# A change to a kernel

A Trainium2 kernel in raw Bass. Each change is traced through the code before it is run; then its result is given, and at the end why.

## The inputs

From the reference program:

~~~python
D_MODEL = 1024
BATCH = 1
SEQ = 1024
DEPTH = 1
DEC_BATCH = 1
DEC_SEQ = 64
PAST_LEN = 1024
CHUNK = 64
Q_BLOCK = 128
H_A = 8
DH_A = 64
H_B = 4
DH_B = 64
DV_B = 2 * DH_B
W_A = H_A * DH_A
W_B = H_B * DV_B
D_FF = 2816
CONV_W = 3
EPS = 1e-6
LAYER_IDX = 1
LAMBDA_INIT = 0.8 - 0.6 * math.exp(-0.3 * (LAYER_IDX - 1))
ALIBI_SLOPES = np.array([2.0 ** (-8.0 * (i + 1) / H_B) for i in range(H_B)], dtype=np.float32)
SPLIT_POINTS = [W_A, 2 * W_A, 3 * W_A, 3 * W_A + H_A,
                3 * W_A + H_A + W_B, 3 * W_A + H_A + 2 * W_B, 3 * W_A + H_A + 3 * W_B,
                3 * W_A + H_A + 3 * W_B + D_MODEL]
N_IN = 3 * W_A + H_A + 3 * W_B + 2 * D_MODEL
kernel_name = 'hybrid_fox_diff_convffn_stream_step'
_drawn_inputs = setup_inputs
def setup_inputs(seed: int = 0) -> dict:
    key = jax.random.key(seed)
    keys = jax.random.split(key, 28)
    def n(i, shape, scale):
        return scale * jax.random.normal(keys[i], shape, jnp.float32)
    return {
        'x_prompt': n(0, (BATCH, SEQ, D_MODEL), 1.0),
        'x_sample': n(1, (DEC_BATCH, DEC_SEQ, D_MODEL), 1.0),
        'cache_a_k': n(2, (DEC_BATCH, PAST_LEN, H_A, DH_A), 1.0),
        'cache_a_v': n(3, (DEC_BATCH, PAST_LEN, H_A, DH_A), 1.0),
        'cache_a_logf': jax.nn.log_sigmoid(2.0 + n(4, (DEC_BATCH, PAST_LEN, H_A), 1.0)),
        'cache_b_k': n(5, (DEC_BATCH, PAST_LEN, H_B, 2, DH_B), 1.0),
        'cache_b_v': n(6, (DEC_BATCH, PAST_LEN, H_B, DV_B), 1.0),
        'state_ffn_conv': n(7, (DEC_BATCH, CONV_W - 1, 2 * D_FF), 1.0),
        'g_attn': 1.0 + n(8, (D_MODEL,), 0.1),
        'w_in': n(9, (D_MODEL, N_IN), D_MODEL ** -0.5),
        'b_f': 2.0 + n(10, (H_A,), 0.5),
        'qn_a': 1.0 + n(11, (DH_A,), 0.1),
        'kn_a': 1.0 + n(12, (DH_A,), 0.1),
        'qn_b': 1.0 + n(13, (DH_B,), 0.1),
        'kn_b': 1.0 + n(14, (DH_B,), 0.1),
        'lambda_q1': n(15, (DH_B,), 0.1),
        'lambda_k1': n(16, (DH_B,), 0.1),
        'lambda_q2': n(17, (DH_B,), 0.1),
        'lambda_k2': n(18, (DH_B,), 0.1),
        'subln_b': 1.0 + n(19, (DV_B,), 0.1),
        'w_oa': n(20, (W_A, D_MODEL), W_A ** -0.5),
        'w_ob': n(21, (W_B, D_MODEL), W_B ** -0.5),
        'w_out': n(22, (D_MODEL, D_MODEL), D_MODEL ** -0.5),
        'g_ffn': 1.0 + n(23, (D_MODEL,), 0.1),
        'w_up': n(24, (D_MODEL, 2 * D_FF), D_MODEL ** -0.5),
        'conv_w': n(25, (CONV_W, 2 * D_FF), CONV_W ** -0.5),
        'conv_b': n(26, (2 * D_FF,), 0.01),
        'w_down': n(27, (D_FF, D_MODEL), D_FF ** -0.5),
    }
def setup_inputs(seed=0):
    import zlib
    import numpy as np
    out = dict(_drawn_inputs(seed))
    spreads = {}
    factors = {'cache_a_logf': 4.407, 'qn_a': 3.28, 'lambda_k2': 4.028, 'conv_b': 8.0}
    for name, (base, spread) in spreads.items():
        noise = np.random.default_rng([zlib.crc32(name.encode()), seed]).standard_normal(out[name].shape)
        drawn = base * np.exp(spread * noise) if base else spread * noise
        out[name] = __import__('jax').numpy.asarray(drawn.astype(out[name].dtype))
    for name, factor in factors.items():
        out[name] = (out[name] * factor).astype(out[name].dtype)
    return out
~~~

## The kernel

This version passes the check below. Parts that the changes do not touch are left out, as marked.

~~~python
import math
from contextlib import ExitStack
import concourse.bass as bass
from concourse import mybir
F32 = mybir.dt.float32
F32R = mybir.dt.float32r
F16 = mybir.dt.float16
BF16 = mybir.dt.bfloat16
I32 = mybir.dt.int32
ALU = mybir.AluOpType
ACT = mybir.ActivationFunctionType
AX = mybir.AxisListType.X
P = 128
D = 1024
T_P = 1024
T_S = 64
T = T_P + T_S
PAST = 1024
KB = D // P
# ... lines 20 to 26 left out
LAMBDA_INIT = 0.8 - 0.6 * math.exp(-0.3 * (1 - 1))
# ... lines 28 to 32 left out
CHUNKS = [(0, 364), (364, 364), (728, 360)]
# ... lines 34 to 39 left out
GROUPS = [8, 7, 7]
PASSES = [(0, 0), (0, 1), (1, 0)]
# ... lines 42 to 52 left out
def unit_plan(kind, nxt):
# ... lines 54 to 68 left out
    later = {"VS0": [("VB",)], "CS0": [("VCL",)], **({"V2": [("VA",)], "VT2": [("RD",)], "G02": [("SCALE",)]} if nxt else {})}
    for a, b in WEIGHTS_AFTER[nxt].items():
        then[a] = then.get(a, []) + [("H", b)]
        later[a] = later.get(a, []) + [("L", b)]
# ... lines 73 to 187 left out
def build(nc, ins, outs):
# ... lines 189 to 218 left out
    sub_g = small[:, 5:6]
# ... lines 220 to 239 left out
    peak_b = sb("peak_b", [P, 4], BF16)
    f_scl = sb("f_scl", [P, 32])
    f_top, f_scale, f_next, f_inv = (f_scl[:, 2 * i:2 * i + 2] for i in range(4))
    x_top, x_scale, x_inv = (f_scl[:, 8 + i:9 + i] for i in range(3))
# ... lines 244 to 252 left out
    psS = pb("psS", [P, 3 * 512])
    psT = pb("psT", [P, 2 * 512])
# ... lines 255 to 257 left out
    ring_d = [banks[0], banks[1], psO]
# ... lines 259 to 279 left out
    rows = sb1("rows", [44, 8, P])
# ... lines 281 to 320 left out
    wraw3 = [sb3(f"wraw3_{s}", [P, KB, P]) for s in range(2)]
    wsp3 = [[sb3(f"w3_{'hl'[h]}{s}", [P, KB, P], F32R) for h in range(2)] for s in range(2)]
    w_f = [[sb3(f"wf_{'hl'[h]}{s}", [P, KB, P], F16)[:] for h in range(2)] for s in range(2)]
# ... lines 324 to 339 left out
    sq4s = [[sb4(f"sq4_{'hl'[h]}{i}", [P, T], F32R) for h in range(2)] for i in range(2)]
    sums_out = [psT[:, 0:CHUNKS[0][1]], psT[:, 512:512 + CHUNKS[1][1]], psO[:, 0:CHUNKS[2][1]]]
    s4.close()
    s3m.close()
    TU = T + 4
    s5 = ExitStack()
    sb5, _ = alloc(s5)
    x2s = [sb5(f"x2_{'hl'[h]}", [P, KB, T], F16) for h in range(2)]
    ub = [sb5(f"u{i}", [P, NT * P + 8]) for i in range(2)]
    ct = [sb5(f"ct{i}", [P, TU - 2]) for i in range(2)]
# ... lines 350 to 356 stand in the diff
    y_tm = [u[:, 0:NT * P].rearrange("p (t c) -> p t c", c=P) for u in ub]
    s5.close()
# ... lines 359 to 370 stand in the diff
        if isinstance(value, int) and value <= 0:
            return
        e.wait_ge(S[name], value)
    def hold(e, name, value, own):
        if isinstance(value, int) and value <= 0:
# ... lines 376 to 383 left out
    J1 = {n: i + 1 for i, n in enumerate(JOBS1)}
# ... lines 385 to 420 left out
    def _(sp):
# ... lines 422 to 494 left out
        base, f0 = 8, 0
        up = w_up.rearrange("(k p) (h j c) -> j h p k c", p=P, c=P, h=2)
        dn = w_down.rearrange("(k p) (i s c) -> i s p k c", p=P, c=P, s=2)
        for ng in GROUPS:
# ... lines 499 to 626 left out
    def _(pe):
        def mm(out, w, x, first, last, **kw):
            return pe.matmul(out, w, x, start=first, stop=last, **kw)
        def split_product(out, ws, xs, kblocks, tok, lo=0, hi=None):
            steps = [(k, ab) for k in kblocks for ab in PASSES]
            for i in range(lo, len(steps) if hi is None else hi):
                k, (a, b) = steps[i]
                r = mm(out, ws[a][:, k, :], xs[b][:, k, tok], i == 0, i == len(steps) - 1)
            return r
# ... lines 636 to 639 left out
        def proj(bank, block_no, slot, c, lo, hi):
            if c == 0 and lo == 0:
                pe.wait_ge(S["wl_d"], block_no)
            c0, m = CHUNKS[c]
# ... lines 644 to 649 left out
        def job(name, n, idx, base_of, U=None, lo=0, hi=None):
# ... lines 651 to 667 left out
            elif kind in ("SQ", "SK"):
# ... lines 669 to 671 left out
                c0, m = CHUNKS[c]
# ... lines 673 to 818 left out
                        pe.sem_inc(S["hold_pe"], 1)
# ... lines 820 to 867 left out
        def merge(i):
            for s in range(2):
                n3 = i * 2 + s
                pe.wait_ge(S["w3l"], n3 + 1)
# ... lines 872 to 897 left out
        def spread_peaks(out, n, number):
            pe.wait_ge(S["fp_d"], number)
            mm(out, ones_b[:], peak_b[:, n:n + 1], True, True).then_inc(S["fp_f"], 1)
        for fb in range(KB):
            pe.wait_ge(S["w3l"], KB + fb + 1)
            for c, (c0, m) in enumerate(CHUNKS):
                j = 3 * fb + c
                if fb >= 6 and c == 2:
                    pe.wait_ge(S["onb"], 1)
                    spread_peaks(psS[:, fb - 6:fb - 5], fb - 6, fb - 5)
                wait(pe, "x1_d", j - 1)
                split_product(banks[j % 2][:, 0:m], wsp3[fb % 2], ms, range(KB), slice(c0, c0 + m)).then_inc(S["wo_f"], 1)
            if fb >= 1:
                sums4(fb - 1)
        pe.wait_ge(S["x1_d"], 3 * KB)
        spread_peaks(psS[:, 2:3], 2, 3)
# ... lines 914 to 928 stand in the diff
                for k in range(KB):
                    pe.wait_ge(S["x2l"], k + 1)
                    for c, (c0, m) in enumerate(CHUNKS):
                        r = split_product(ring_u[c][:, 0:m], w_f[0], x2s, range(KB), slice(c0, c0 + m), 3 * k, 3 * k + 3)
                        if k == KB - 1:
                            r.then_inc(S["up_f"], 1)
                    if k == 4:
# ... lines 936 to 950 stand in the diff
                for s in range(2):
                    pe.wait_ge(S["w3l"], i * 2 + (blk + s + 1))
# ... lines 953 to 962 stand in the diff
                                         edges[:, 2 * x:2 * x + 2, :].rearrange("p r b -> p (r b)"),
# ... lines 964 to 971 stand in the diff
                        for part, out in enumerate((psT[:, 0:512], psT[:, 512:1024], psS[:, 0:512])):
                            x = 3 * s + part
                            pe.wait_ge(S["yT_free"], i * 6 + (x + 1))
                            if part == 0:
                                pe.wait_ge(S["dn_free"], i * 6 + (24 * gi + 3 * s + 6))
                            for j, t in enumerate(TGROUPS[part]):
                                n = T_S if t == 8 else P
# ... lines 979 to 991 stand in the diff
        def copy(out, in_, **kw):
            return act.activation(out, in_, ACT.Copy, **kw)
        act.wait_ge(S["idt"], 2)
        copy(ident_r[:], ident[:]).then_inc(S["idr"], 1)
        act.wait_ge(S["msk"], 2)
        copy(mask_r[:], maskf[:]).then_inc(S["idr"], 1)
        def w_high(slot, home, batch, sem_name=None, value=None):
# ... lines 999 to 1001 left out
            copy(wsp[slot][0][:], wraw[home], scale=w_scale[:, home:home + 1]).then_inc(S["wh_d"], 1)
        def evacuate(name, n, idx, base_of, U=None):
# ... lines 1004 to 1010 left out
            if kind in ("F", "Q", "K", "V", "G0", "G1"):
                c0, m = CHUNKS[c]
# ... lines 1013 to 1031 left out
            elif kind in ("SQ", "SK"):
                c0, m = CHUNKS[c]
# ... lines 1034 to 1050 left out
            elif kind in ("VS", "CS"):
                if U is not None:
                    act.wait_ge(S["vb_d" if kind == "CS" else "cb2_d"], U.u + 1)
# ... lines 1054 to 1188 left out
        def body(U):
            u = U.u
            for it in U.plan:
# ... lines 1192 to 1217 left out
                elif it[0] == "SQO":
# ... lines 1219 to 1221 left out
                    if g == 1:
                        act.wait_ge(S["iv_d"], u + 1)
# ... lines 1224 to 1239 left out
                elif it[0] == "OFIN" and U.kind == "B":
                    act.wait_ge(S["ssq_d"], u - 3)
                    act.activation(rsub, sumsq, ACT.Sqrt, bias=eps_t, scale=1.0 / P).then_inc(S["rs_d"], 1)
# ... lines 1243 to 1252 left out
        def w3_high(s, loaded, sem_name, value):
            act.wait_ge(S[f"w3_s{s}"], loaded)
            wait(act, sem_name, value)
            copy(wsp3[s][0][:], wraw3[s][:]).then_inc(S["w3h"], 1)
        def out_high(k):
            copy(os_[0][:, k, :], o_raw[k]).then_inc(S["oh_d"], 1)
# ... lines 1259 to 1268 left out
        def merge(i):
            for s in range(2):
                for c, (c0, m) in enumerate(CHUNKS):
                    j, x = i * 6 + (3 * s + c), (3 * s + c) % 2
                    act.wait_ge(S["mg_d"], j + 1)
                    if isinstance(i, int) and j == 0:
                        act.wait_ge(S["ol_d"], UNITS)
                    copy(ms[0][:, i * 2 + s, c0:c0 + m], mt[x][0][:, 0:m], scale=0.5).then_inc(S["m_h"], 1)
                w3_high(s, (i * 32 + 64) if (isinstance(i, int) and i < 3) or not isinstance(i, int) else 144,
                        "mg_f", i * 6 + (3 * s + 3))
        merge(0)
        with act.Fori(1, 3) as i:
# ... lines 1281 to 1283 left out
        copy(ones_r[:], ones4[:]).then_inc(S["ones_d"], 1)
        def square4(fb):
            act.wait_ge(S["x1_d"], 3 * fb + 3)
            wait(act, "ms4_f", fb - 1)
            act.activation(sq4[fb % 2][:], x1[:, fb, :], ACT.Square).then_inc(S["sq4_d"], 1)
            act.wait_ge(S["sq4_d"], fb + 1)
# ... lines 1290 to 1295 stand in the diff
            if fb < 6:
                w3_high(fb % 2, 128 + 16 * (fb // 2 + 2), "wo_f", 3 * fb + 3)
            else:
                act.wait_ge(S["wo_f"], 3 * fb + 3)
                act.wait_ge(S["fs_d"], 3 * (fb - 5))
# ... lines 1301 to 1303 left out
        for k in range(KB):
            copy(x2s[0][:, k, :], x1[:, k, :], scale=x_gain[:, k:k + 1]).then_inc(S["x2h"], 1)
# ... lines 1306 to 1308 left out
        for c, (c0, n) in enumerate(CHUNKS):
            act.activation(rstd4[:, c0:c0 + n], sums_out[c], ACT.Sqrt, bias=eps_t).then_inc(S["sqrt4"], 1)
        act.sem_inc(S["yT_free"], 3)
        act.wait_ge(S["pads"], 4)
        pair, f0 = 8, 0
        state = cstate.rearrange("p (r b) -> p b r", r=2)
        for gi, ng in enumerate(GROUPS):
            if gi:
                act.wait_ge(S["dn_f"], 24 * gi)
            def pair_of(i, more):
                for h in range(2):
                    act.wait_ge(S["u_free"], i * 2 + (2 * f0 + h + 1))
                    copy(ub[h][:, T_P + 2:T_P + 4], state[:, i + (f0 + FB * h), :]).then_inc(S["state_d"], 1)
                    act.wait_ge(S["state_d"], i * 2 + (2 * f0 + h + 1))
                    act.wait_ge(S["up_free"], i * 6 + (6 * f0 + 3 * h + 9))
                    act.wait_ge(S["gl_free"], i + (f0 + 1))
                    b = i + (f0 + FB * h)
                    act.activation(ct[h][:], ub[h][:, 2:TU], ACT.Identity, scale=taps[2][:, bass.ds(b, 1)],
                                   bias=cbias[:, bass.ds(b, 1)]).then_inc(S["ct_a"], 1)
                    if h == 1 and not more:
# ... lines 1329 to 1345 stand in the diff
            pair += ng
            f0 += ng
            final = gi == len(GROUPS) - 1
            if final:
                for x in range(2):
                    act.wait_ge(S["edgeT_f"], x + 1)
                    copy(edge_rows[:, x, :], psT[0:4 * FB, 512 * x:512 * x + P]).then_inc(S["edgeT_e"], 1)
            def down(i):
                for s in range(2):
# ... lines 1355 to 1365 stand in the diff
                            act.wait_ge(S["yT_f"], i * 6 + (3 * s + part + 1))
                            bank = (psT[:, 0:512], psT[:, 512:1024], psS[:, 0:512])[part]
                            whole = 3 if part < 2 else 2
                            r = copy(y_tm[s][:, 3 * part:3 * part + whole, :],
                                     bank[:, 0:whole * P].rearrange("p (t c) -> p t c", c=P))
                            if part == 2:
                                r = copy(y_tm[s][0:T_S, 8, :], bank[0:T_S, 2 * P:3 * P])
                            r.then_inc(S["yT_free"], 1)
            if final:
                down(0)
                with act.Fori(1, 3) as i:
                    down(i)
                down(3)
            else:
                with act.Fori(0, 3) as i:
                    down(i)
                down(3)
            pair += 4
    @block.vector
    def _(dve):
# ... lines 1386 to 1390 left out
        def high_of(t):
            return t.bitcast(F32)
        def rest(out, in_, high):
            return dve.tensor_tensor(out, in_, high_of(high), ALU.subtract)
        def scaled_rest(out, in_, scale, high):
            return dve.scalar_tensor_tensor(out, in_, scale, high, ALU.mult, ALU.subtract)
        dve.memset(one_t, 1.0)
        dve.memset(ones_b[:], 1.0).then_inc(S["onb"], 1)
        def w_low(slot, home, number):
            dve.wait_ge(S["wh_d"], number)
            scaled_rest(wsp[slot][1][:], wraw[home], w_scale[:, home:home + 1], wsp[slot][0][:]).then_inc(S["wl_d"], 1)
        def w_peak(home, loaded):
            dve.wait_ge(S[f"wraw_s{home}"], loaded * 16)
            dve.tensor_reduce(out=peak_w[:, home:home + 1], in_=wraw[home].rearrange("p k c -> p (k c)"), axis=AX,
                              op=ALU.max, apply_absolute_value=True).then_inc(S["wa_d"], 1)
        def power_of(top, scale, inverse, found, steps, before, headroom):
            dve.tensor_scalar(top, found, 2.0 ** -100, None, ALU.max).then_inc(S[steps], 1)
            dve.wait_ge(S[steps], before + 1)
            dve.tensor_scalar(top.bitcast(I32), top.bitcast(I32), EXPONENT, None, ALU.bitwise_and).then_inc(S[steps], 1)
            dve.wait_ge(S[steps], before + 2)
            dve.tensor_scalar(inverse.bitcast(I32), top.bitcast(I32), float(-headroom * ONE_EXP), None, ALU.add)
            dve.tensor_scalar(scale.bitcast(I32), top.bitcast(I32), -1.0, float((254 + headroom) * ONE_EXP),
                              ALU.mult, ALU.add).then_inc(S[steps], 1)
            dve.wait_ge(S[steps], before + 3)
        def w_power(number, found, batch, more):
            lo, hi = batch
            dve.wait_ge(S["wp_f"], number)
            power_of(w_top[:, lo:hi], w_scale[:, lo:hi], w_inv[:, lo:hi], found[:, 0:hi - lo], "ws_d", number * 4 - 4, 14)
            dve.tensor_tensor(w_inv[:, lo:hi], w_inv[:, lo:hi], more, ALU.mult).then_inc(S["ws_d"], 1)
# ... lines 1420 to 1424 left out
        dve.tensor_copy(w_more[:, 0:5], w_inv[:, 5:6].broadcast_to([P, 5])).then_inc(S["gs_d"], 1)
# ... lines 1426 to 1437 left out
        def x_low(t):
# ... lines 1439 to 1442 left out
            scaled_rest(low, src, 1.0, high).then_inc(S["xl_s"], 1)
# ... lines 1444 to 1465 left out
        w_peak(PROLOGUE_BLOCKS["K"][2], 1)
        x_low(8)
        w_peak(PROLOGUE_BLOCKS["V"][2], 1)
# ... lines 1469 to 1475 stand in the diff
        dve.tensor_reduce(out=lamt[:, 128:130], in_=lamt[:, 0:128].rearrange("p (a d) -> p a d", a=2),
                          axis=AX, op=ALU.add).then_inc(S["lam_v"], 1)
        def invert_roots(U=None):
# ... lines 1479 to 1486 left out
        def split_qkv(U=None, parts=(0, 1, 2)):
            n = 0 if U is None else U.u * 3 + 3
            for part in parts:
                dve.wait_ge(S["sph_d"], n + part + 1)
                if part == 2:
                    scaled_rest(v_hl[:, 0:8, 1, :], v_tm[:, 0:8, :], v_scale, v_hl[:, 0:8, 0, :]).then_inc(S["spl_d"], 1)
                else:
                    low, whole, high = ((qs[1][:], zq[:], qs[0][:]), (ks[1][:], zk[:], ks[0][:]))[part]
                    rest(low, whole, high).then_inc(S["spl_d"], 1)
        def scale_of(found, scale, inverse, n0, p_inverse):
            top = scl[:, 1:2]
            for n, step in enumerate((
# ... lines 1499 to 1502 left out
                step().then_inc(S["scd"], 1)
                dve.wait_ge(S["scd"], n0 + n + 1)
            dve.tensor_scalar(scale.bitcast(I32), top.bitcast(I32), -1.0, float(268 * ONE_EXP), ALU.mult, ALU.add)
            return dve.tensor_scalar(inverse, inverse, p_inverse, None, ALU.mult).then_inc(S[found], 1)
        def peak_of_v(U=None):
            dve.wait_ge(S["pj_d"], J1["V2"] if U is None else U.j0 + U.job["V2"])
            dve.tensor_reduce(out=v_peak, in_=zv[:, 0:T_P], axis=AX, op=ALU.max,
                              apply_absolute_value=True).then_inc(S["va_d"], 1)
        def scale_v(U=None):
            dve.wait_ge(S["pj_d"], J1["VS0"] if U is None else U.j0 + U.job["VS0"])
            to_b = U is not None and U.next_kind == "B"
            scale_of("vb_d", v_scale, v_inv, 0 if U is None else U.u * 8 + 8, p_inv_b if to_b else 1.0 / P_SCALE)
        def cached_k_low(n, bank, c):
            dve.wait_ge(S["pj_d"], n)
            rest(kcs[1][:, 512 * c:512 * c + 512], bank[:], kcs[0][:, 512 * c:512 * c + 512]).then_inc(S["kcl_d"], 1)
        LINKS = 13
        for it in PROLOGUE_PLAN:
            if isinstance(it, str):
                if it[:2] == "KC":
                    cached_k_low(J1[it], bank_of(J1[it], None), int(it[2]))
            elif it[0] == "FORGET":
                dve.wait_ge(S["lam_a"], 1)
                link(dve.tensor_tensor(neg_lam, lamt[:, 131:132], lamt[:, 130:131], ALU.subtract))
                link(dve.tensor_scalar(neg_lam, neg_lam, -LAMBDA_INIT, None, ALU.add))
                link(dve.tensor_scalar(p_scale_b, neg_lam, -1.0, None, ALU.mult))
                link(dve.tensor_tensor(p_scale_b, p_scale_b, neg_lam, ALU.max))
                link(dve.tensor_scalar(p_scale_b, p_scale_b, float(T), 1.0, ALU.mult, ALU.add))
# ... lines 1530 to 1536 stand in the diff
                dve.tensor_tensor(logf[:], fz[:], fa[:], ALU.subtract).then_inc(S["lf_d"], 1)
                dve.wait_ge(S["lf_d"], 1)
                dve.wait_ge(S["pool1"], 1)
                dve.wait_ge(S["clT_e"], 1)
                dve.tensor_tensor_scan(csum[:, 0, 0:T_P], fones[:, 0:T_P], logf[:, 0:T_P], 0.0,
                                       ALU.mult, ALU.add).then_inc(S["csum_d"], 1)
                dve.tensor_tensor_scan(csum[:, 1, 0:PAST], fones[:, 0:PAST], clog[:], 0.0,
                                       ALU.mult, ALU.add).then_inc(S["csum_d"], 1)
                dve.wait_ge(S["csum_d"], 2)
                dve.tensor_tensor_scan(csum[:, 1, PAST:T], fones[:, PAST:T], logf[:, T_P:T],
                                       csum[:, 1, PAST - 1:PAST], ALU.mult, ALU.add).then_inc(S["csum_d"], 1)
# ... lines 1548 to 1556 left out
            elif it[0] == "X":
                k = it[1]
                if k % 2:
                    dve.wait_ge(S["xT_f"], k + 1)
                    dve.tensor_copy(xT[:, k, 0:T_P], psT[:])
                    dve.tensor_copy(xT[:, k, T_P:T], psO[:, 0:T_S]).then_inc(S["xe_d"], 1)
# ... lines 1563 to 1574 left out
        def body(U):
# ... lines 1576 to 1578 left out
            for it in U.plan:
# ... lines 1580 to 1582 left out
                elif it[0] == "GS":
                    dve.wait_ge(S["pj_d"], U.j0)
                    dve.wait_ge(S["vb_d"], u + 1)
                    dve.tensor_copy(o_inv, v_inv).then_inc(S["iv_d"], 1)
# ... lines 1587 to 1594 left out
                elif it[0] == "CA":
                    dve.wait_ge(S["ld_vc"], u * 16 + 16)
                    dve.tensor_reduce(out=scl[:, 4:5], in_=vc_raw.rearrange("p t c -> p (t c)"), axis=AX, op=ALU.max,
                                      apply_absolute_value=True)
                    dve.tensor_reduce(out=scl[:, 5:6], in_=v_tm[:, 8, :], axis=AX, op=ALU.max,
                                      apply_absolute_value=True).then_inc(S["cm_d"], 1)
                    dve.wait_ge(S["cm_d"], u + 1)
                    dve.tensor_tensor(c_peak, scl[:, 4:5], scl[:, 5:6], ALU.max).then_inc(S["ca_d"], 1)
# ... lines 1603 to 1664 left out
                elif it[0] == "AV":
# ... lines 1666 to 1672 left out
                    dve.tensor_reduce(out=o_tm[rows_o, i, w * m:w * m + w],
                                      in_=psO[rows_o, 0:2 * w].rearrange("p (a d) -> p d a", a=2),
                                      axis=AX, op=ALU.add).then_inc(S["o_d"], 1)
# ... lines 1676 to 1693 left out
                elif it[0] == "OFIN":
# ... lines 1695 to 1699 left out
                    dve.tensor_tensor(sumsq, sumsq, inv0[:], ALU.mult).then_inc(S["ssq_d"], 1)
# ... lines 1701 to 1718 left out
        def w3_low(s, number):
            dve.wait_ge(S["w3h"], number)
            rest(wsp3[s][1][:], wraw3[s][:], wsp3[s][0][:]).then_inc(S["w3l"], 1)
        def out_low(k):
            dve.wait_ge(S["oh_d"], k + 1)
            rest(os_[1][:, LOW_AT[k], :], o_raw[k], os_[0][:, k, :]).then_inc(S["ol_d"], 1)
# ... lines 1725 to 1727 left out
        def merge(i):
            for s in range(2):
                for c, (c0, m) in enumerate(CHUNKS):
# ... lines 1731 to 1739 left out
                    dve.tensor_tensor(mt[x][0][:, 0:m], mt[x][0][:, 0:m], mt[x][1][:, 0:m], ALU.add).then_inc(S["mg_d"], 1)
# ... lines 1741 to 1747 left out
        def square_low(fb):
            dve.wait_ge(S["sq4h"], fb + 1)
            rest(sq4s[fb % 2][1][:], sq4[fb % 2][:], sq4s[fb % 2][0][:]).then_inc(S["sq4l"], 1)
        def peak(s, loaded):
            dve.wait_ge(S[f"w3_s{s}"], loaded)
            dve.tensor_reduce(out=peak_b[:, s:s + 1], in_=wraw3[s][:].rearrange("p k c -> p (k c)"), axis=AX,
                              op=ALU.max, apply_absolute_value=True).then_inc(S["fp_d"], 1)
        def power_scale(found, before, top, scale, inverse, bank, done):
# ... lines 1756 to 1760 left out
            dve.tensor_scalar(inverse.bitcast(I32), top.bitcast(I32), float(-14 * ONE_EXP), None, ALU.add)
            dve.tensor_scalar(scale.bitcast(I32), top.bitcast(I32), -1.0, float(268 * ONE_EXP), ALU.mult, ALU.add
                              ).then_inc(S[done], 1)
        def up_scale(s, found, steps, bank):
# ... lines 1765 to 1773 stand in the diff
            for c, (c0, m) in enumerate(CHUNKS):
                j = 3 * fb + c
                dve.wait_ge(S["wo_f"], j + 1)
                if c == 0:
                    dve.wait_ge(S[f"ld_xi{fb % 2}"], 16 * (fb // 2 + 1))
                dve.tensor_tensor(x1[:, fb, c0:c0 + m], banks[j % 2][:, 0:m], x_in[fb % 2][:, c0:c0 + m],
                                  ALU.add).then_inc(S["x1_d"], 1)
                dve.wait_ge(S["x1_d"], j + 1)
                r = dve.tensor_reduce(out=x_peaks[:, j:j + 1], in_=x1[:, fb, c0:c0 + m], axis=AX, op=ALU.max,
                                      apply_absolute_value=True)
            if fb >= 6:
                up_scale(fb - 6, fb - 5, 3 * (fb - 6), psS)
# ... lines 1786 to 1789 left out
            else:
                if fb == KB - 1:
# ... lines 1792 to 1797 left out
                    dve.tensor_reduce(out=peak_b[:, 2:3], in_=x_peaks[:], axis=AX, op=ALU.max,
                                      apply_absolute_value=True).then_inc(S["fp_d"], 1)
# ... lines 1800 to 1803 left out
                dve.wait_ge(S["w3h"], KB + 2 + fb + 1)
                up_low(fb % 2)
        dve.sem_inc(S["up_free"], 6)
        dve.sem_inc(S["dn_free"], 3)
        dve.wait_ge(S["x1_d"], 3 * KB)
        for k in range(KB):
            dve.wait_ge(S["x2h"], k + 1)
            scaled_rest(x2s[1][:, k, :], x1[:, k, :], x_gain[:, k:k + 1], x2s[0][:, k, :]).then_inc(S["x2l"], 1)
            if k == 3:
                square_low(KB - 1)
        peak(0, 64 + 16 * 10)
        dve.wait_ge(S["sqrt4"], 3)
        link(dve.reciprocal(rstd4[:], rstd4[:]))
        for h in range(2):
            dve.memset(ub[h][:, 0:2], 0.0).then_inc(S["pads"], 1)
            dve.memset(ct[h][:, 0:2], 0.0).then_inc(S["pads"], 1)
        dve.sem_inc(S["u_free"], 2)
# ... lines 1821 to 1828 stand in the diff
                    for c, (c0, m) in enumerate(CHUNKS):
                        x = 3 * h + c
                        dve.wait_ge(S["up_f"], i * 6 + (6 * f0 + x + 1))
                        src = ring_u[x]
                        if c < 2:
                            r = dve.scalar_tensor_tensor(ub[h][:, c0 + 2:c0 + 2 + m], src[:, 0:m], inv, rstd4[:, c0:c0 + m],
                                                         ALU.mult, ALU.mult)
                        else:
                            dve.scalar_tensor_tensor(ub[h][:, c0 + 2:T_P + 2], src[:, 0:T_P - c0], inv, rstd4[:, c0:T_P],
                                                     ALU.mult, ALU.mult)
# ... lines 1839 to 1850 stand in the diff
                                             ALU.mult, ALU.add).then_inc(S["c1_d"], 1)
                    gap = TU - 2 - T_P
                    dve.tensor_copy(edges[:, :, b].rearrange("p (a r) -> p a r", r=2),
                                    ub[h][:, T_P:T_P + 2 * gap].rearrange("p (a r) -> p a r", r=gap)[:, :, 0:2]
                                    ).then_inc(S["edge_d"], 1)
                    dve.wait_ge(S["c1_d"], i * 2 + (2 * f0 + h + 1))
                    dve.scalar_tensor_tensor(ct[h][:], ub[h][:, 0:TU - 2], taps[0][:, bass.ds(b, 1)], ct[h][:],
# ... lines 1858 to 1924 stand in the diff
        "state_ffn_conv", "g_attn", "w_in", "b_f", "qn_a", "kn_a", "qn_b", "kn_b",
        "lambda_q1", "lambda_k1", "lambda_q2", "lambda_k2", "subln_b", "w_oa", "w_ob", "w_out",
        "g_ffn", "w_up", "conv_w", "conv_b", "w_down"]
_OUTS = [(1, T_P, D), (1, T_S, D),
         (1, T_P, 8, 64), (1, T_P, 8, 64), (1, T_P, 8), (1, T_P, 4, 2, 64), (1, T_P, 4, 128), (1, 2, 2 * D_FF),
# ... lines 1930 to 1946 left out
~~~

## The check

Each version is built for the chip and then run in the instruction-level simulator with its race detector on. The run must end, and the outputs must be finite and agree with the reference within bounds. A version can fail by a data race, a semaphore race, a deadlock, NaN or inf, wrong values, a read of memory that it has not written, or a refusal by the build. The simulator fills memory that was never written with NaN and refuses most reads of bytes that still belong to an earlier tile. The race detector takes semaphore waits and drains, with what follows from them, as order. Queue order serves between TensorE's matmuls and transposes, except in the row-tile case below; on another engine it does not order a compute instruction's write after an earlier compute instruction's read, whatever the distance. It also counts as data races, when nothing orders them, two engines on one PSUM bank and 32-partition quadrant, reads included; two matmuls from different row tiles of one tiling mode into one bank and quadrant; and two Pool instructions in which different Q7 cores both read or both write the same 16 partitions, the cores being counted from each operand's start partition. A wait on an engine's compute instruction covers its earlier compute instructions. Most reads of SBUF or PSUM bytes last written under another tensor's name are refused, padding included.

## Change 1, to the kernel above

~~~diff
--- before.py
+++ after.py
@@ -350,7 +350,12 @@
     rstd4 = sb5("rstd4", [P, T])
     sb5("x2_pad", [P, KB * T - T - 2 * (NT * P + 8 + TU - 2)])
     sb5("x1_stays", [P, KB, T])
-    gsp = [sb5(f"g_{'hl'[h]}", [P, max(GROUPS), T], F32R) for h in range(2)]
+    gsp = [sb5(f"g_{'hl'[h]}", [P, max(GROUPS) - 1, T], F16) for h in range(2)]
+    g_last = [sb5(f"glast_{'hl'[h]}", [P, T], F32R) for h in range(2)]
+    w_last = [[sb5(f"wlast_{'hl'[h]}{i}", [P, P], F32R) for h in range(2)] for i in range(2)]
+    g_scl = sb5("g_scl", [P, 16])
+    g_found, g_top, g_scale, g_inv = g_scl[:, 0:1], g_scl[:, 1:2], g_scl[:, 2:3], g_scl[:, 8:16]
+    sb5("g_stays", [P, (2 * max(GROUPS) * T - (max(GROUPS) - 1) * T - 2 * T - 4 * P - 16)])
     edges = sb5("edges", [P, 4, 2 * FB])
     edge_rows = sb5("edge_rows", [4 * FB, 2, P])
     y_blk = [c[:, 0:T] for c in ct]
@@ -359,12 +364,12 @@
     s3.close()
     names = ("ld_vec ld_t0 ld_t1 ld_t2 ld_t3 ld_gain xe_a xe_d ld_small ld_clog lf_out c_out x_out "
              "idt cst dst msk vecT vecD xT_f sq_d ms_f sqrt1 xh_s xl_s xh_d pool1 "
-             "fz_e fchain lf_d csum_d clT_f clT_e lfT_f lfT_e lam_v lam_a small_d vpad "
+             "fz_e fchain lf_d csum_d clT_f clT_e lfT_f lfT_e lam_v lam_a vpad "
              "wraw_s0 wraw_s1 wraw_s2 wraw_s3 wraw_s4 wh_d wl_d pj_f pj_d kcl_d s_f s_d p_d rd_d cb_d t_f th_d tl_d av_f o_d om_d "
              "rs_d of_d sq_rt rt_d norm_d sph_d spl_d vch_d vcl_d dch st_v st_k st_g0 st_g1 ld_vc ld_kc ld_cum "
              "w3_s0 w3_s1 w3h w3l oh_d ol_d mg_f mg_d ld_g gmul m_h m_l ld_xi0 ld_xi1 wo_f x1_d sq4_d sq4h sq4l "
              "ms4_f sqrt4 x2h x2l on4 ones_d up_f up_free u_free edge_d edge_o edgeT_f edgeT_e ct_a c1_d silu_d gm_d gh_d gl_free dn_f dn_free "
-             "hold_pe cm_d ssq_d va_d vb_d ca_d cb2_d scd iv_d spb_d "
+             "hold_pe cm_d ssq_d va_d vb_d ca_d cb2_d scd iv_d gx_d rw_d "
              "wa_d wp_f ws_d gs_d gh2_d fp_d fp_f fs_d fi_d xp_d xs_d onb dst_a dst_m idr ms_o ms_i rt_o rt_i state_d yT_f yT_free y_o0 y_o1 pads hold_dve hold_pool dchain").split()
     S = {n: sem(n) for n in names}
     def wait(e, name, value):
@@ -914,15 +919,15 @@
         blk, f0 = 2 * KB, 0
         for gi, ng in enumerate(GROUPS):
             pe.wait_ge(S["dn_free"], 24 * gi + 3)
-            def up(i, h, more):
+            def up(i, h):
                 pe.wait_ge(S["w3l"], i * 2 + (blk + h + 1))
                 for c, (c0, m) in enumerate(CHUNKS):
                     x = 3 * h + c
                     pe.wait_ge(S["up_free"], i * 6 + (6 * f0 + x + 1))
                     split_product(ring_u[x][:, 0:m], w_f[h], x2s, range(KB), slice(c0, c0 + m)
                                   ).then_inc(S["up_f"], 1)
-                    if more and c == 2:
-                        spread_peaks(psT[:, h:h + 1], h, i * 2 + (2 * f0 + h + 4))
+                    if c == 2:
+                        spread_peaks(psT[:, h:h + 1], h, i * 2 + (blk - 2 * KB + h + 4))
             if gi == 0:
                 pe.wait_ge(S["w3l"], blk + 1)
                 pe.wait_ge(S["up_free"], 6)
@@ -936,15 +941,14 @@
                         sums4(KB - 1)
                 pe.wait_ge(S["sqrt4"], 3)
                 spread_peaks(psT[:, 0:1], 0, 4)
-                up(0, 1, True)
-            with pe.Fori(1 if gi == 0 else 0, ng - 1) as i:
-                up(i, 0, True)
-                up(i, 1, True)
-            up(ng - 1, 0, False)
-            up(ng - 1, 1, False)
+                up(0, 1)
+            with pe.Fori(1 if gi == 0 else 0, ng) as i:
+                up(i, 0)
+                up(i, 1)
             f0 += ng
             blk += 2 * ng
             final = gi == len(GROUPS) - 1
+            tops = psS[:, 1024:1026] if final else psT[:, 0:2]
             pe.wait_ge(S["gl_free"], f0)
             pe.wait_ge(S["up_free"], 6 * f0 + 6)
             def down(i):
@@ -953,10 +957,12 @@
                     for c, (c0, m) in enumerate(CHUNKS):
                         x = 3 * s + c
                         pe.wait_ge(S["dn_free"], i * 6 + (24 * gi + x + 1))
-                        split_product(ring_d[c][:, 0:m], wsp3[s], gsp, range(ng), slice(c0, c0 + m), 0, 3 * ng - 3)
-                        if not final and isinstance(i, int) and i == 3 and c == 1:
-                            spread_peaks(psT[:, s:s + 1], s, 2 * f0 + s + 2)
-                    if final and isinstance(i, int) and s == 0:
+                        split_product(ring_d[c][:, 0:m], w_f[s], gsp, range(ng - 1), slice(c0, c0 + m), 0, 3 * ng - 4)
+                        mm(ring_d[c][:, 0:m], w_f[s][PASSES[2][0]][:, ng - 2, :], gsp[PASSES[2][1]][:, ng - 2, c0:c0 + m],
+                           False, False)
+                        if c == 1 and not (final and isinstance(i, int) and i == 3):
+                            spread_peaks(tops[:, s:s + 1], s, i * 2 + (blk - 2 * KB + s + 4))
+                    if final and isinstance(i, int) and i == 0 and s == 0:
                         pe.wait_ge(S["edge_d"], 2 * FB)
                         for x in range(2):
                             pe.transpose(psT[0:4 * FB, 512 * x:512 * x + P],
@@ -964,8 +970,9 @@
                                          ident[:]).then_inc(S["edgeT_f"], 1)
                     pe.wait_ge(S["gl_free"], f0 + 1)
                     for c, (c0, m) in enumerate(CHUNKS):
-                        split_product(ring_d[c][:, 0:m], wsp3[s], gsp, range(ng), slice(c0, c0 + m), 3 * ng - 3
-                                      ).then_inc(S["dn_f"], 1)
+                        for x3, (a, b) in enumerate(PASSES):
+                            r = mm(ring_d[c][:, 0:m], w_last[s][a][:], g_last[b][:, c0:c0 + m], False, x3 == 2)
+                        r.then_inc(S["dn_f"], 1)
                     if final:
                         if s == 0:
                             pe.wait_ge(S["edgeT_e"], 2)
@@ -979,13 +986,9 @@
                                 r = pe.transpose(out[0:n, P * j:P * j + P], y_blk[s][:, P * t:P * t + n], ident[:])
                             r.then_inc(S["yT_f"], 1)
             down(0)
-            if final:
-                with pe.Fori(1, 4) as i:
-                    down(i)
-            else:
-                with pe.Fori(1, 3) as i:
-                    down(i)
-                down(3)
+            with pe.Fori(1, 3) as i:
+                down(i)
+            down(3)
             blk += 8
     @block.scalar
     def _(act):
@@ -1290,6 +1293,9 @@
             copy(sq4s[fb % 2][0][:], sq4[fb % 2][:]).then_inc(S["sq4h"], 1)
         def up_high(s):
             copy(w_f[s][0], wraw3[s][:], scale=f_scale[:, s:s + 1]).then_inc(S["w3h"], 1)
+        def down_high(s, ng):
+            copy(w_f[s][0][:, 0:ng - 1, :], wraw3[s][:, 0:ng - 1, :], scale=f_scale[:, s:s + 1])
+            copy(w_last[s][0][:], wraw3[s][:, ng - 1, :], scale=f_scale[:, s:s + 1]).then_inc(S["w3h"], 1)
         for fb in range(KB):
             if fb < KB - 1:
                 square4(fb)
@@ -1329,17 +1335,22 @@
                         act.wait_ge(S["u_free"], i * 2 + (2 * f0 + 3))
                         act.activation(ct[0][:], ct[0][:], ACT.Silu).then_inc(S["silu_d"], 1)
                     act.wait_ge(S[f"w3_s{h}"], i * 16 + (64 + 16 * (pair + 2)))
+                    act.wait_ge(S["fs_d"], i * 6 + (6 * pair + 3 * h + 9 - 48))
                     if more:
-                        act.wait_ge(S["fs_d"], i * 6 + (6 * f0 + 3 * h + 9))
                         up_high(h)
                     else:
-                        copy(wsp3[h][0][:], wraw3[h][:]).then_inc(S["w3h"], 1)
+                        down_high(h, ng)
                 if more:
                     act.wait_ge(S["u_free"], i * 2 + (2 * f0 + 3))
                     act.activation(ct[0][:], ct[0][:], ACT.Silu).then_inc(S["silu_d"], 1)
-                act.wait_ge(S["gm_d"], i + (f0 + 1))
-                copy(gsp[0][:, i, 0:T_P], ct[1][:, 0:T_P])
-                copy(gsp[0][:, i, T_P:T], ct[1][:, T_P + 2:TU - 2]).then_inc(S["gh_d"], 1)
+                if more:
+                    act.wait_ge(S["gx_d"], i * 4 + (4 * (f0 - gi) + 4))
+                    copy(gsp[0][:, i, 0:T_P], ct[1][:, 0:T_P], scale=g_scale)
+                    copy(gsp[0][:, i, T_P:T], ct[1][:, T_P + 2:TU - 2], scale=g_scale).then_inc(S["gh_d"], 1)
+                else:
+                    act.wait_ge(S["gm_d"], i + (f0 + 1))
+                    copy(g_last[0][:, 0:T_P], ct[1][:, 0:T_P])
+                    copy(g_last[0][:, T_P:T], ct[1][:, T_P + 2:TU - 2]).then_inc(S["gh_d"], 1)
             with act.Fori(0, ng - 1) as i:
                 pair_of(i, True)
             pair_of(ng - 1, False)
@@ -1355,11 +1366,11 @@
                     if not (final and isinstance(i, int) and i == 3):
                         act.wait_ge(S[f"w3_s{s}"], i * 16 + (64 + 16 * (pair + 2)))
                         act.wait_ge(S["dn_f"], i * 6 + (24 * gi + 3 * s + 3))
+                        act.wait_ge(S["fs_d"], i * 6 + (6 * pair + 3 * s + 9 - 48))
                         if isinstance(i, int) and i == 3:
-                            act.wait_ge(S["fs_d"], 6 * f0 + 3 * s + 3)
                             up_high(s)
                         else:
-                            copy(wsp3[s][0][:], wraw3[s][:]).then_inc(S["w3h"], 1)
+                            down_high(s, ng)
                     if final:
                         wait(act, f"y_o{s}", i * 32)
                         for part in range(3):
@@ -1469,7 +1480,7 @@
         dve.wait_ge(S["ld_small"], 16 * 14)
         dve.tensor_scalar(gq_a, gq_a, -DH ** -0.5, None, ALU.mult)
         dve.tensor_scalar(gq_b, gq_b, -DH ** -0.5, None, ALU.mult)
-        dve.tensor_scalar(sub_g, sub_g, 1.0 - LAMBDA_INIT, None, ALU.mult).then_inc(S["small_d"], 1)
+        dve.tensor_scalar(sub_g, sub_g, 1.0 - LAMBDA_INIT, None, ALU.mult)
         dve.tensor_tensor(lamt[:, 0:DH], lamv[:, 0, :], lamv[:, 1, :], ALU.mult).then_inc(S["lam_v"], 1)
         dve.tensor_tensor(lamt[:, DH:2 * DH], lamv[:, 2, :], lamv[:, 3, :], ALU.mult).then_inc(S["lam_v"], 1)
         dve.wait_ge(S["lam_v"], 2)
@@ -1530,7 +1541,7 @@
                 link(dve.tensor_scalar(p_scale_b.bitcast(I32), p_scale_b.bitcast(I32), EXPONENT, None, ALU.bitwise_and))
                 link(dve.tensor_scalar(p_inv_b.bitcast(I32), p_scale_b.bitcast(I32), float(-14 * ONE_EXP), None, ALU.add))
                 dve.tensor_scalar(p_scale_b.bitcast(I32), p_scale_b.bitcast(I32), -1.0, float(268 * ONE_EXP),
-                                  ALU.mult, ALU.add).then_inc(S["spb_d"], 1)
+                                  ALU.mult, ALU.add)
                 dve.wait_ge(S["fz_e"], 3)
                 dve.tensor_scalar(fz[:], fz[:], 0.0, None, ALU.min).then_inc(S["fchain"], 1)
                 dve.wait_ge(S["fchain"], 1)
@@ -1765,9 +1776,21 @@
             power_scale(found, steps, f_top[:, s:s + 1], f_scale[:, s:s + 1], f_next[:, s:s + 1], bank[:, s:s + 1], "fs_d")
         def up_low(s):
             scaled_rest(w_f[s][1], wraw3[s][:], f_scale[:, s:s + 1], w_f[s][0]).then_inc(S["w3l"], 1)
-        def take_inverse(steps):
+        def take_inverse(steps, kind="up"):
             dve.wait_ge(S["fs_d"], steps)
-            dve.tensor_scalar(f_inv, f_next, x_inv, None, ALU.mult).then_inc(S["fi_d"], 1)
+            dve.tensor_scalar(f_inv, f_next, x_inv if kind == "up" else 1.0, None, ALU.mult).then_inc(S["fi_d"], 1)
+        def down_peak(s, loaded, ng, number):
+            dve.wait_ge(S[f"w3_s{s}"], loaded)
+            rows = wraw3[s][:, 0:ng - 1, :]
+            dve.tensor_tensor(rows, rows, g_inv[:, 0:ng - 1].rearrange("p (k a) -> p k a", a=1).broadcast_to([P, ng - 1, P]),
+                              ALU.mult).then_inc(S["rw_d"], 1)
+            dve.wait_ge(S["rw_d"], number)
+            dve.tensor_reduce(out=peak_b[:, s:s + 1], in_=rows.rearrange("p k c -> p (k c)"), axis=AX,
+                              op=ALU.max, apply_absolute_value=True).then_inc(S["fp_d"], 1)
+        def down_low(s, ng):
+            scaled_rest(w_f[s][1][:, 0:ng - 1, :], wraw3[s][:, 0:ng - 1, :], f_scale[:, s:s + 1], w_f[s][0][:, 0:ng - 1, :])
+            scaled_rest(w_last[s][1][:], wraw3[s][:, ng - 1, :], f_scale[:, s:s + 1], high_of(w_last[s][0][:])
+                        ).then_inc(S["w3l"], 1)
         for fb in range(KB):
             if fb >= 6:
                 peak(fb - 6, 128 + 16 * 5)
@@ -1821,8 +1844,9 @@
         dve.sem_inc(S["gl_free"], 1)
         blk, f0 = 2 * KB, 0
         for gi, ng in enumerate(GROUPS):
-            def pair_of(i, more, later):
-                dve.wait_ge(S["fi_d"], i + (f0 + 1))
+            def pair_of(i, follows, later):
+                pp = blk // 2 - KB
+                dve.wait_ge(S["fi_d"], i + (pp + 1))
                 for h in range(2):
                     dve.wait_ge(S["u_free"], i * 2 + (2 * f0 + h + 1))
                     inv = f_inv[:, h:h + 1]
@@ -1839,12 +1863,13 @@
                             r = dve.scalar_tensor_tensor(ub[h][:, T_P + 4:TU], src[:, T_P - c0:m], inv, rstd4[:, T_P:T],
                                                          ALU.mult, ALU.mult)
                         r.then_inc(S["up_free"], 1)
-                        if more and x == 2:
-                            up_scale(0, i * 2 + (2 * f0 + 4), i * 6 + (6 * f0 + 6), psT)
-                        if more and x == 5:
-                            up_scale(1, i * 2 + (2 * f0 + 5), i * 6 + (6 * f0 + 9), psT)
-                    if more and h == 0:
-                        peak(1, i * 16 + (64 + 16 * (blk // 2 + 2)))
+                        if c == 2:
+                            up_scale(h, i * 2 + (2 * pp + h + 4), i * 6 + (6 * pp + 3 * h + 6), psT)
+                    if h == 0:
+                        if follows == "up":
+                            peak(1, i * 16 + (64 + 16 * (pp + 10)))
+                        else:
+                            down_peak(1, 64 + 16 * (i + pp + 10), ng, 8 * gi + 2)
                     b = i + (f0 + FB * h)
                     dve.wait_ge(S["ct_a"], i * 2 + (2 * f0 + h + 1))
                     dve.scalar_tensor_tensor(ct[h][:], ub[h][:, 1:TU - 1], taps[1][:, bass.ds(b, 1)], ct[h][:],
@@ -1858,67 +1883,83 @@
                                              ALU.mult, ALU.add).then_inc(S["u_free"], 1)
                     if h == 0:
                         dve.wait_ge(S["w3h"], i * 2 + (blk + 3))
-                        if more:
+                        if follows == "up":
                             up_low(0)
                         else:
-                            rest(wsp3[0][1][:], wraw3[0][:], wsp3[0][0][:]).then_inc(S["w3l"], 1)
-                if more:
+                            down_low(0, ng)
+                if follows == "up":
                     dve.wait_ge(S["w3h"], i * 2 + (blk + 4))
                     up_low(1)
                 dve.wait_ge(S["silu_d"], i + (f0 + 1))
                 dve.wait_ge(S["u_free"], i * 2 + (2 * f0 + 4))
                 dve.tensor_tensor(ct[1][:], ct[0][:], ct[1][:], ALU.mult).then_inc(S["gm_d"], 1)
-                if not more:
+                if follows == "up":
+                    steps = 4 * (f0 - gi)
+                    dve.wait_ge(S["gm_d"], i + (f0 + 1))
+                    dve.tensor_reduce(out=g_found, in_=ct[1][:], axis=AX, op=ALU.max, apply_absolute_value=True
+                                      ).then_inc(S["gx_d"], 1)
+                    dve.wait_ge(S["gx_d"], i * 4 + (steps + 1))
+                    power_of(g_top, g_scale, g_inv[:, bass.ds(i, 1)], g_found, "gx_d", i * 4 + (steps + 1), 14)
+                else:
                     dve.wait_ge(S["w3h"], i * 2 + (blk + 4))
-                    rest(wsp3[1][1][:], wraw3[1][:], wsp3[1][0][:]).then_inc(S["w3l"], 1)
-                if later:
-                    peak(0, i * 16 + (64 + 16 * (blk // 2 + 3)))
+                    down_low(1, ng)
+                if later == "up":
+                    peak(0, i * 16 + (64 + 16 * (pp + 11)))
+                else:
+                    down_peak(0, 64 + 16 * (i + pp + 11), ng, 8 * gi + (1 if follows == "up" else 3))
                 dve.wait_ge(S["gh_d"], i + (f0 + 1))
-                rest(gsp[1][:, i, 0:T_P], ct[1][:, 0:T_P], gsp[0][:, i, 0:T_P])
-                rest(gsp[1][:, i, T_P:T], ct[1][:, T_P + 2:TU - 2], gsp[0][:, i, T_P:T]).then_inc(S["gl_free"], 1)
-                if more:
-                    take_inverse(i * 6 + (6 * f0 + 12))
+                if follows == "up":
+                    scaled_rest(gsp[1][:, i, 0:T_P], ct[1][:, 0:T_P], g_scale, gsp[0][:, i, 0:T_P])
+                    scaled_rest(gsp[1][:, i, T_P:T], ct[1][:, T_P + 2:TU - 2], g_scale, gsp[0][:, i, T_P:T]
+                                ).then_inc(S["gl_free"], 1)
+                else:
+                    rest(g_last[1][:, 0:T_P], ct[1][:, 0:T_P], g_last[0][:, 0:T_P])
+                    rest(g_last[1][:, T_P:T], ct[1][:, T_P + 2:TU - 2], g_last[0][:, T_P:T]).then_inc(S["gl_free"], 1)
+                take_inverse(i * 6 + (6 * pp + 12), follows)
             if gi == 0:
-                pair_of(0, True, True)
+                pair_of(0, "up", "up")
             with dve.Fori(1 if gi == 0 else 0, ng - 2) as i:
-                pair_of(i, True, True)
-            pair_of(ng - 2, True, False)
-            pair_of(ng - 1, False, False)
+                pair_of(i, "up", "up")
+            pair_of(ng - 2, "up", "down")
+            pair_of(ng - 1, "down", "down")
             f0 += ng
             blk += 2 * ng
             final = gi == len(GROUPS) - 1
-            def down(i):
-                more = not final and isinstance(i, int) and i == 3
-                if more:
-                    peak(0, 64 + 16 * (blk // 2 + 5))
+            tops = psS[:, 1024:1026] if final else psT[:, 0:2]
+            def down(i, follows, later):
+                pp = blk // 2 - KB
+                dve.wait_ge(S["fi_d"], i + (pp + 1))
                 for s in range(2):
                     for c, (c0, m) in enumerate(CHUNKS):
                         x = 3 * s + c
                         dve.wait_ge(S["dn_f"], i * 6 + (24 * gi + x + 1))
                         now = x1[:, i * 2 + s, c0:c0 + m]
                         out = y_blk[s][:, c0:c0 + m] if final else now
-                        dve.tensor_tensor(out, ring_d[x % 3][:, 0:m], now, ALU.add).then_inc(S["dn_free"], 1)
-                        if more and c == 0:
-                            up_scale(s, 2 * f0 + s + 2, 6 * f0 + 3 * s, psT)
-                    if not (final and isinstance(i, int)):
+                        dve.scalar_tensor_tensor(out, ring_d[x % 3][:, 0:m], f_inv[:, s:s + 1], now, ALU.mult, ALU.add
+                                                 ).then_inc(S["dn_free"], 1)
+                        if follows and c == 0:
+                            up_scale(s, i * 2 + (2 * pp + s + 4), i * 6 + (6 * pp + 3 * s + 6), tops)
+                    if follows:
                         dve.wait_ge(S["w3h"], i * 2 + (blk + 3 + s))
-                        if more:
+                        if follows == "up":
                             up_low(s)
-                            if s == 0:
-                                peak(1, 64 + 16 * (blk // 2 + 5))
                         else:
-                            rest(wsp3[s][1][:], wraw3[s][:], wsp3[s][0][:]).then_inc(S["w3l"], 1)
-                if more:
-                    take_inverse(6 * f0 + 6)
-                    peak(0, 64 + 16 * (blk // 2 + 6))
-            if final:
-                with dve.Fori(0, 3) as i:
-                    down(i)
-                down(3)
-            else:
-                with dve.Fori(0, 3) as i:
-                    down(i)
-                down(3)
+                            down_low(s, ng)
+                        if s == 0 and follows == "up":
+                            peak(1, i * 16 + (64 + 16 * (pp + 10)))
+                        elif s == 0:
+                            down_peak(1, i * 16 + (64 + 16 * (pp + 10)), ng, i * 2 + (8 * gi + 4))
+                if follows:
+                    dve.wait_ge(S["dn_free"], i * 6 + (24 * gi + 9))
+                    take_inverse(i * 6 + (6 * pp + 12), follows)
+                if later == "up":
+                    peak(0, i * 16 + (64 + 16 * (pp + 11)))
+                elif later == "down":
+                    down_peak(0, i * 16 + (64 + 16 * (pp + 11)), ng, i * 2 + (8 * gi + 5))
+            with dve.Fori(0, 2) as i:
+                down(i, "down", "down")
+            down(2, "down", None if final else "up")
+            down(3, None if final else "up", None if final else "up")
             blk += 8
     ctx.close()
 _INS = ["x_prompt", "x_sample", "cache_a_k", "cache_a_v", "cache_a_logf", "cache_b_k", "cache_b_v",
~~~

### Trace

**Step 1. The hunks in order.**
- Allocations: `gsp` becomes two F16 tensors of 7 k-blocks. `g_last` and `w_last` (F32R), `g_scl` and the filler `g_stays` are new.
- Semaphores: `small_d` and `spb_d` leave; `gx_d` and `rw_d` enter.
- PE up: every pair now spreads a peak into `psT[:, h]`; the loops run to `ng`.
- PE down: F16 `w_f` × `gsp` for ng-1 blocks, then F32R `w_last` × `g_last`. Peaks go to `tops`; `down(3)` is peeled in all groups.
- ACT: `down_high`; `fs_d` waits on all paths; scaled `gsp` copies, or `g_last` for the last pair.
- DVE prologue: two increments dropped.
- DVE helpers: `take_inverse` gets a kind; `down_peak` and `down_low` are new.
- DVE pairs and down: `pp` numbering, g power per pair, evacuation multiplied by `f_inv`.

**Step 2. Space.** The old `gsp` took 2·8·1088 = 17408 words. The new tensors take 7·1088 = 7616 (F16, two tensors), g_last 2176, w_last 512 and g_scl 16. The filler is 17408−7616−2176−512−16 = 7088 words. The total is again 17408, and each piece is a multiple of 32 bytes, so `edges` does not move.

**Step 3. Removed semaphores.** Are `small_d` and `spb_d` waited on anywhere? No printed line does so, but many lines are left out. For order, `lam_v` follows the `sub_g` write on DVE, and `lf_d` follows the `p_scale_b` write. The printed code shows no lost wait.

**Step 4. PE accumulation in down.** With ng = 8, `range(ng - 1)` gives 21 steps. `0, 3 * ng - 4` issues steps 0 to 19, with start only at 0. The separate `mm` issues step 20 as (1,0) at k = 6 with False, False, so the group stays open. The three F32R products then end with `x3 == 2` as stop. For ng = 7 there are 18 steps, 0 to 16 plus step 17. Each matmul pairs equal dtypes, and each bank of `ring_d` holds one group.

**Step 5. Peak counters.** Three peaks precede the loop, then `peak(0)` gives fp_d 4. Pair 0: PE spreads 4; `up_scale(0, 4, 6)`; `peak(1)` gives 5; PE spreads 5; `up_scale(1, 5, 9)`; the later peak gives 6; `take_inverse(12)`. Pair 7 (pp 0) uses 18 and 19, steps 48 and 51. In down of group 0, blk = 32 and pp = 8: i = 0 uses 20 and 21, steps 54 and 57; i = 3 uses 26 and 27. Group 1 starts with blk = 40, pp = 12: 28. PE's `blk - 2 * KB` equals 2·pp throughout. ACT's `6 * pair - 48` is 6·pp: at pair 16 and i = 0 it waits for 57, exactly after `up_scale(0)` from 54. The counts agree. In the final group down(3) spreads nothing, scales nothing and converts nothing; PE, ACT and DVE each carry that exclusion.

**Step 6. fi_d.** Each pair and each down with `follows` adds one, so a nonfinal group adds ng+4, which is the growth of pp. `fi_d >= i + pp + 1` is therefore exact.

**Step 7. rw_d.** Group 0: pair 6 later 1; pair 7 gives 2 and 3; down(0) 4 and 5; down(1) 6 and 7; down(2) 8. Group 1 starts at 9. No value is skipped. The load thresholds follow the same alternation: slot 1 waits pp+10 and slot 0 waits pp+11, matching ACT's `pair + 2` of the same and the next trip.

**Step 8. gx_d.** A pair with `follows == "up"` adds four: the reduce, then three in `power_of`. Group 1 begins at 4·(8−1) = 28; its pair 0 waits 29, then 30, 31, 32, and ACT waits 32. The last `power_of` wait also covers the inverse written just before it.

**Step 9. Can `down_peak` read an unwritten g_inv column?** Its first use in group 0 is in pair 6, after `power_of` wrote column 6 and waited. Columns 0 to 6 are `0:ng - 1`. In group 1 only 0 to 5 are read. Rewriting a column in the next group follows reads that the `rw_d` waits completed. `g_found` reduces all of `ct[1]`, whose pads and gap are defined by `ub`, so the read is finite.

**Step 10. Write after read on DVE, where queue order does not serve.**
- `f_inv` in down: `dve.wait_ge(S["dn_free"], i * 6 + (24 * gi + 9))` is 3 + 6 evacuations at i = 0, so all reads are done. In pairs the `u_free` wait stands after the evacuation.
- `f_next`: `take_inverse` reads it, and the next `up_scale` comes after the `fi_d` wait.
- `f_scale`: the next write needs fp_f, from a peak issued after `down_low`, which itself waited for ACT's `w3h`.
- `g_scale`: ACT's read is covered by `gh_d`; DVE's own read is covered by `gl_free`, then ACT's `ct_a`, then DVE's wait on it.

**Step 11. Weight buffers across engines.** Does ACT overwrite `w_f[h]` while PE reads it? In a pair, fs_d comes from an `up_scale(h)` placed after the evacuation that waited for up_f of chunk 2; PE has finished that slot. In down, `dn_f` at 3s+3 covers both `w_f[s]` and `w_last[s]`. The first `w_last` and `g_last` writes of a group follow `dn_f >= 24 * gi`. The in-place product on `wraw3` precedes ACT's read through rw_d, fp_f and fs_d. The release to DMA lies in left-out lines; `w3l` still follows the last read.

**Step 12. PSUM.** PE writes `psT[:, 1]` in the bank from which DVE reads `psT[:, 0]`, and the Trainium skill's PSUM page makes that a collision whatever the columns. `peak(1)` or `down_peak(1)` comes after `up_scale(0)` on DVE, and the spread waits for its fp_d; the reverse direction holds through the later peak. In the final group the last psT read precedes the `edge_d` increment, which PE awaits before the edge transposes. Peaks then use psS bank 2, apart from yT's psS bank 0, after `up_free` 6·f0+6 freed it.

**Step 13. Cycle.** In down, DVE's c = 0 evacuation needs dn_f, given after PE's spread at c == 1, which needs peak s. Peak 0 came in the previous trip; peak 1 comes after `down_low(0)`, which needs ACT's `down_high(0)`, which needs dn_f 3 and `up_scale(0)`. All of these are earlier. In pair ng-1, `down_peak(1)` needs a load whose slot the previous `up_low(1)` released. The loader's own queue order is left out; no printed wait makes a cycle.

**Step 14. Values.** `gsp` is g·2^14/top, below 2^15, and rows of w carry top·2^-14, so the product is unchanged. `f_scale` is common to F16 and F32R blocks and `f_inv` undoes it, without `x_inv` for down. The peak skips the last block, but F32R cannot overflow there. The summed peak keeps F16 below 2^15, and high plus low parts keep precision.

**Step 15. Legality.** The DVE evacuation has one PSUM input and one SBUF tensor input; its scalar is `[P, 1]`. All operands start at partition 0. ACT's pointer scale is already used by the other copies.

**Step 16. Forecast.** No fault was found. The riskiest new access is the `f_inv` rewrite during down, closed by the `dn_free` wait at 24·gi+9. The remaining doubt is the left-out load queue and any unseen use of the removed names. A pass is expected.

Verdict before the run: it passes the check (chance of passing: 80 in 100).

### Result

The version passed the check. It also gave the right result on a Trainium2 chip.

## Why change 1 passed

A near version failed with a data race:

~~~text
RaceCondition: Single-core race (core 0)
WRITE(f_scl) without proper synchronization with prior op READ(f_scl) which is DVE instruction #1901, but this WRITE is only synchronized with DVE instructions through #1899.
[cut]
~~~

From that version to this one:

~~~diff
--- before.py
+++ after.py
@@ -963,5 +963,5 @@
                         if c == 1 and not (final and isinstance(i, int) and i == 3):
                             spread_peaks(tops[:, s:s + 1], s, i * 2 + (blk - 2 * KB + s + 4))
-                    if final and isinstance(i, int) and s == 0:
+                    if final and isinstance(i, int) and i == 0 and s == 0:
                         pe.wait_ge(S["edge_d"], 2 * FB)
                         for x in range(2):
@@ -1951,4 +1951,5 @@
                             down_peak(1, i * 16 + (64 + 16 * (pp + 10)), ng, i * 2 + (8 * gi + 4))
                 if follows:
+                    dve.wait_ge(S["dn_free"], i * 6 + (24 * gi + 9))
                     take_inverse(i * 6 + (6 * pp + 12), follows)
                 if later == "up":
~~~

The place most easily broken is `f_inv` in `down`. Each evacuation now reads `f_inv[:, s:s + 1]`, and `take_inverse` then rewrites `f_inv` on the same engine. The rule comes from the check: outside TensorE, queue order does not order a compute instruction's write after an earlier compute instruction's read.

`dve.wait_ge(S["dn_free"], i * 6 + (24 * gi + 9))` supplies the order. `dn_free` starts at 3, gains 24 per group and 6 per trip; at i = 0 the wait is 24·gi + 9 = 24·gi + 3 + 6, so all six reads are complete.

The near version lacks this line. Its other difference, on PE, repeats the edge transposes in the final group's `down(3)` and touches no `f_scl`. There `take_inverse` waits only for `fs_d`, whose last increment comes from `up_scale` at `c == 0` of s = 1. The evacuations for c = 1 and c = 2 are issued later and are not covered. The later `w3h` wait does not help, since ACT gives that after `dn_f` and `fs_d`, neither of which follows these last two `dn_free` increments. The message fits: a WRITE of `f_scl`, a DVE READ at #1901, order only through #1899. It names no line, so the pair is likely one of these last reads and the write in `take_inverse`. In pairs the `u_free` wait does this work. Whether the near version would go wrong on a chip was not run.

The trace in hindsight. The forecast was right. Step 10 decided it: "3 + 6 evacuations at i = 0, so all reads are done", and that recounts to 9, the wait's constant in group 0. The near version's message confirms that this wait is needed.



Step 3 rested partly on left-out lines; the pass settles that no remaining wait needs `small_d` or `spb_d`. Steps 11 and 13 left the weight loader's queue unseen; the result shows no race or deadlock there in the simulator, and the chip run ended with the right result.

To carry over. When an evacuation begins to read a per-partition scale that the same non-TensorE engine rewrites each trip, check that the rewrite comes after an explicit drain or after a wait of that engine, direct or through other engines' waits and later signals, that follows from a semaphore raised by the last reading instruction or a later compute instruction of that engine, not by a step issued before it.
